# A change to a kernel

A Trainium2 kernel in raw Bass. Each change is traced through the code before it is run; then its result is given, and at the end why.

## The inputs

From the reference program:

~~~python
D_MODEL = 1024
BATCH = 1
SEQ = 512
DEPTH = 1
CHUNK = 64
MIX_WIDTH = D_MODEL
HG_WIDTH = MIX_WIDTH // 2
CONV_WIDTH = MIX_WIDTH - HG_WIDTH
HG_EXPAND = 128
HG_HEADS = HG_WIDTH // HG_EXPAND
HG_DK = HG_EXPAND
HG_DV = HG_WIDTH // HG_HEADS
CONV_K = 3
N_MEM = 256
XA_HEADS = 4
XA_HEAD_DIM = D_MODEL // XA_HEADS
D_FF = ((8 * D_MODEL // 3 + 255) // 256) * 256
IN_COLS = 4 * HG_WIDTH + 3 * CONV_WIDTH
EPS = 1e-6
kernel_name = "hymba_hgrn2_shortconv_macaron_block"
_drawn_inputs = setup_inputs
def setup_inputs(seed: int = 0) -> dict:
    key = jax.random.key(seed)
    ks = iter(jax.random.split(key, 32))
    def nrm(shape, scale):
        return jax.random.normal(next(ks), shape, jnp.float32) * scale
    def gain(shape):
        return 1.0 + nrm(shape, 0.02)
    L = DEPTH
    return {
        "x": nrm((BATCH, SEQ, D_MODEL), 1.0),
        "mem": nrm((BATCH, N_MEM, D_MODEL), 1.0),
        "ffn1_norm": gain((L, D_MODEL)),
        "ffn1_w_gu": nrm((L, D_MODEL, 2 * D_FF), D_MODEL ** -0.5),
        "ffn1_w_down": nrm((L, D_FF, D_MODEL), D_FF ** -0.5),
        "mix_norm": gain((L, D_MODEL)),
        "w_in": nrm((L, D_MODEL, IN_COLS), D_MODEL ** -0.5),
        "lb_logits": nrm((DEPTH + 1, HG_WIDTH), 0.5),
        "hg_norm": gain((L, HG_DV)),
        "conv_w": nrm((L, CONV_K, CONV_WIDTH), CONV_K ** -0.5),
        "conv_norm": gain((L, CONV_WIDTH)),
        "w_out": nrm((L, MIX_WIDTH, D_MODEL), MIX_WIDTH ** -0.5),
        "xa_norm": gain((L, D_MODEL)),
        "mem_norm": gain((L, D_MODEL)),
        "xa_wq": nrm((L, D_MODEL, D_MODEL), D_MODEL ** -0.5),
        "xa_wkv": nrm((L, D_MODEL, 2 * D_MODEL), D_MODEL ** -0.5),
        "xa_wo": nrm((L, D_MODEL, D_MODEL), D_MODEL ** -0.5),
        "ffn2_norm": gain((L, D_MODEL)),
        "ffn2_w_gu": nrm((L, D_MODEL, 2 * D_FF), D_MODEL ** -0.5),
        "ffn2_w_down": nrm((L, D_FF, D_MODEL), D_FF ** -0.5),
        "final_norm": gain((D_MODEL,)),
    }
def setup_inputs(seed=0):
    import zlib
    import numpy as np
    out = dict(_drawn_inputs(seed))
    spreads = {}
    factors = {'ffn1_norm': 5.079,
     'lb_logits': 3.118,
     'hg_norm': 8.0,
     'conv_norm': 4.782,
     'xa_norm': 8.0,
     'mem_norm': 8.0,
     'ffn2_norm': 8.0,
     'final_norm': 2.952}
    for name, (base, spread) in spreads.items():
        noise = np.random.default_rng([zlib.crc32(name.encode()), seed]).standard_normal(out[name].shape)
        drawn = base * np.exp(spread * noise) if base else spread * noise
        out[name] = __import__('jax').numpy.asarray(drawn.astype(out[name].dtype))
    for name, factor in factors.items():
        out[name] = (out[name] * factor).astype(out[name].dtype)
    return out
~~~

## The kernel

This version passes the check below. Parts that the changes do not touch are left out, as marked.

~~~python
import concourse.bass as bass
from concourse import mybir
from contextlib import ExitStack
D = 1024
T = 512
KC = D // 128
FF = 2816
FC = FF // 128
HEADS = 4
CC = 4
M = 256
XH = 4
CHUNK = 128
NCH = T // CHUNK
TT = T // 128
EPS = 1e-6
HALVES = [slice(0, T // 2), slice(T // 2, T)]
SLOTS = 4
UNIT = 1024
DOWN_SPLIT = [8, 8, 6]
# ... lines 21 to 23 left out
U_FFN1 = 0
N_UP = 2 * FC
N_DOWN = KC * len(DOWN_SPLIT)
# ... lines 27 to 43 left out
U_WO = _u
U_FFN2 = U_WO + KC
U_DOWN2 = U_FFN2 + N_UP
NU = U_DOWN2 + N_DOWN
NF = 20
PRE = [6, 4]
ST = [NF - n for n in PRE]
# ... lines 51 to 57 stand in the diff
               ("hgn", 1), ("convn", CC), ("convw", 3 * CC), ("lb", 2 * HEADS)):
    PARAMS[_n] = _at
    _at += _w
NPAR = _at
HEAD_START = [1, 7, 12, 17]
HEAD_STEPS = [("A", 0), ("L", 0), ("L", 1), ("L", 2), ("K", 0), ("Q", 0), ("S", 0), ("O", 0), ("N", 0)]
STEPS = [[(kind, h, a) for h in range(HEADS) for r, (kind, a) in enumerate(HEAD_STEPS)
# ... lines 65 to 67 left out
def block_kernel(nc, w_all, x_t, mem_t, params, consts_mask, ident_d, out):
# ... lines 69 to 74 left out
    MULT, ADD, SUB = ALU.mult, ALU.add, ALU.subtract
    ctx = ExitStack()
    with ctx:
        def sb(name, shape, dt=f32, where=ctx):
            return where.enter_context(nc.sbuf_tensor(name, shape, dt))
# ... lines 80 to 87 stand in the diff
        rstd = sb("rstd", [128, T])
        acc = sb("acc", [128, T])
        sq = sb("sq", [128, 2, T])
        gbuf = sb("gbuf", [128, 2, T])
        ubuf = sb("ubuf", [128, 2, T])
        convV, lf = ubuf[:, 0, :], ubuf[:, 1, :]
        half_tanh = gbuf[:, 0, :]
# ... lines 95 to 125 stand in the diff
        mix_mem = ExitStack()
        qb = sb("qb", [128, 2, T], f32, mix_mem)
        fb = sb("fb", [128, 2, T], f32, mix_mem)
        gb = sb("gb", [128, 2, T], f32, mix_mem)
        V = sb("V", [128, TT, 512], f32, mix_mem)
# ... lines 131 to 133 left out
        attn = sb("attn", [128, TT, 128], f32, mix_mem)
        eb = sb("eb", [128, T], f32, mix_mem)
        kd = sb("kd", [128, T], f32, mix_mem)
        kdT = sb("kdT", [128, TT, 128], f32, mix_mem)
        S = sb("S", [128, NCH - 1, 128], f32, mix_mem)
# ... lines 139 to 164 left out
        bank = [ctx.enter_context(nc.psum_tensor(f"bank{i}", [128, 512], f32)) for i in range(4)]
        score_bank = [ctx.enter_context(nc.psum_tensor(f"score{i}", [128, 512], f32)) for i in range(2)]
        o_bank = ctx.enter_context(nc.psum_tensor("o_bank", [128, 512], f32))
        n_bank = ctx.enter_context(nc.psum_tensor("n_bank", [128, 512], f32))
        E_bank = [score_bank[0][:, 0:Q], bank[3][:, 0:Q]]
# ... lines 170 to 190 left out
        hi_ready = sem("hi_ready")
        lo_ready = sem("lo_ready")
        unit_used = sem("unit_used")
# ... lines 194 to 202 left out
        hid_new = sem("hid_new")
        hid_hi = sem("hid_hi")
# ... lines 205 to 250 left out
        r1_done = sem("r1_done")
# ... lines 252 to 318 left out
        def _(sp):
            sp.dma_start(par[:, :], params).then_inc(par_loaded, 16)
# ... lines 321 to 329 left out
            def whole(first, last):
                with sp.Fori(first // SLOTS, last // SLOTS) as i:
                    for c in range(SLOTS):
                        sp.wait_ge(lo_ready, i * SLOTS + (c - SLOTS + 1))
                        sp.dma_start(raw[:, c, :], w_all[bass.ds(i * SLOTS + c, 1), :, :].rearrange("a p n -> p (a n)"))\
                          .then_inc(raw_loaded[c], 16)
            def pairs(u0, which):
                for j in range(ST[which]):
                    u, p = u0 + 2 * (PRE[which] + j), j % 2
                    if j < 2:
                        sp.wait_ge(lo_ready, u - 2)
# ... lines 341 to 345 left out
                    sp.dma_start(raw[:, 2 * p, :], w_all[u, :, :]).then_inc(raw_loaded[2 * p], 16)
                    sp.dma_start(a22[p], w_all[u + 1, :, T:2 * T]).then_inc(a22_loaded[p], 16)
                for c in range(SLOTS):
                    if c % 2 == 0:
                        sp.wait_ge(sums_made, ST[0] * which + ST[which] - 1 + c // 2)
                    sp.dma_start(raw[:, c, :], w_all[u0 + P_UNIT + c, :, :]).then_inc(raw_loaded[c], 16)
            whole(SLOTS, 2 * PRE[0])
            pairs(U_FFN1, 0)
            whole(U_FFN1 + P_UNIT + SLOTS, U_FFN2 + 2 * PRE[1])
            pairs(U_FFN2, 1)
            whole(U_FFN2 + P_UNIT + SLOTS, NU)
            for h in range(2):
                for m in range(0, KC, 2):
                    sp.wait_ge(out_new, KC // 2 * h + m // 2 + 1)
                    sp.dma_start(out[m:m + 2, :, HALVES[h]].rearrange("a p t -> p a t"), x[:, m:m + 2, HALVES[h]])\
                      .then_inc(out_stored, 16)
# ... lines 362 to 371 stand in the diff
                    for c in range(SLOTS):
                        pool.wait_ge(hi_ready, i * SLOTS + (c + 1))
                        lo(c)
            def add_up(u0, which, j):
                p = j % 2
                u = u0 + 2 * (PRE[which] + j) + 1
                pool.wait_ge(raw_loaded[u % SLOTS], u // SLOTS * 16)
                pool.dma_start(raw[:, 2 * p + 1, :], w_all[u, :, :], accum_op=ADD).then_inc(up_added[p], 16)
            def pairs(u0, which):
                for j in range(ST[which]):
                    add_up(u0, which, j)
                pool.wait_ge(lo_ready, u0 + P_UNIT)
# ... lines 384 to 397 stand in the diff
            def ahead_loop(first, i4, c):
                u = first + c + SLOTS
# ... lines 400 to 406 stand in the diff
                nc.scalar.activation(sq[:, n % 2, :], src, ACT.Square).then_inc(sq_ready, 1)
            def new_x(phase, m, qn, split=True, i=None):
                xs = x[:, m, :] if i is None else x[:, bass.ds(i * 4 + m, 1), :].rearrange("p a t -> p (a t)")
                if i is None:
                    act.wait_ge(group_read, X_GROUP[phase] + m + 5)
                if split:
# ... lines 413 to 418 left out
                    nc.scalar.activation(dst, xs, ACT.Copy, scale=gcol).then_inc(x_hi, 1)
# ... lines 420 to 423 left out
            def link(ins):
                own[0] += 1
                ins.then_inc(act_step, 1)
# ... lines 427 to 433 left out
            def ffn(norm, which):
                u0, g0, hb = (U_FFN1, G_UP1, 0) if which == 0 else (U_FFN2, G_UP2, FC)
                n0 = ST[0] * which
                pre, st, old = PRE[which], ST[which], OLD[which]
                def silu(j):
                    act.wait_ge(group_read, g0 + 2 * j + 5)
                    nc.scalar.activation(gbuf[:, j % 2, :], gbuf[:, j % 2, :], ACT.Silu).then_inc(silu_ready, 1)
                def silu_new(j):
                    act.wait_ge(unit_used, u0 + 2 * j + 1)
                    if j < old + 2:
                        act.wait_ge(hid_new, OLD[0] * which + j - 1)
                    nc.scalar.activation(gbuf[:, j % 2, :], bank[(g0 + 2 * j) % 4][:, :], ACT.Silu).then_inc(silu_ready, 1)
                def x_split(i):
# ... lines 447 to 449 left out
                    else:
                        act.wait_ge(unit_used, u0 + 2 * old)
                    nc.scalar.activation(xh[:, 2 * i:2 * i + 2, :], xn[:, 2 * i:2 * i + 2, :], ACT.Copy).then_inc(xn_hi, 1)
                def t_split(o):
                    act.wait_ge(t_new, 4 * which + o + 1)
                    nc.scalar.activation(t_h[o], t_f[o], ACT.Copy).then_inc(t_hi, 1)
                def a22_split(p, at, used):
                    act.wait_ge(a22_loaded[p], at)
                    act.wait_ge(unit_used, used)
                    nc.scalar.activation(a22_h[p], a22[p], ACT.Copy).then_inc(a22_hi, 1)
                def g2_split(u, at, used):
# ... lines 461 to 467 stand in the diff
                    us = u0 + 2 * (pre + j)
                    act.wait_ge(sums_made, n + 1)
                    act.wait_ge(unit_used, u + us)
                    nc.scalar.activation(sum_h, sums, ACT.Copy).then_inc(sums_hi, 1)
                    act.wait_ge(r1_done, n + 1)
                    nc.scalar.activation(p1[p], E_bank[p], ACT.Copy).then_inc(p1_kept, 1)
                    if i is None:
                        ahead(us - 2)
                    else:
                        ahead_loop(us - 2, u, 0)
                    if j < st - 1:
                        at = 16 * ((j + 1) // 2 + 1 + ST[0] // 2 * which)
                        g2_split(us + 3, at if i is None else i * 16 + at, u + us)
                    else:
                        ahead(us - 1)
# ... lines 483 to 490 stand in the diff
                    nc.scalar.activation(v2, E_bank[p], ACT.Copy).then_inc(v2_kept, 1)
                    act.wait_ge(gate_made, n + 1)
                    nc.scalar.activation(gbuf[:, p, :], gbuf[:, p, :], ACT.Silu).then_inc(silu_ready, 1)
# ... lines 494 to 500 stand in the diff
                inverse_root(norm, rstd[:, :], n_bank[:, :], D)
                ahead(u0)
                if which == 0:
                    silu(0)
                    ahead(u0 + 1)
                    ahead(u0 + 2)
                    silu(1)
                    ahead(u0 + 3)
                    ahead(u0 + 4)
                    ahead(u0 + 5)
# ... lines 511 to 524 left out
                else:
# ... lines 526 to 531 left out
                    ahead(u0 + 3)
# ... lines 533 to 535 left out
                    ahead(u0 + 4)
                    g2_split(u0 + 2 * pre + 1, 16 * (1 + ST[0] // 2 * which), u0 + 6)
                    a22_split(0, 16 * (1 + ST[0] // 2 * which), u0 + 5)
                    silu_new(3)
                with act.Fori(0, (st - 2) // 2) as i:
                    pair(0, i)
                    pair(1, i)
# ... lines 543 to 548 stand in the diff
                    hid_split(n)
                silu_new(NF)
                ahead(up)
                for n in range(5, 8):
                    hid_split(n)
                ahead(up + 1)
                for n in range(8, NF // 2):
                    hid_split(n)
                hid_last(NF)
                silu_new(NF + 1)
                ahead(up + 2)
# ... lines 560 to 588 left out
            for k in range(KC):
                ks = slice(128 * k, 128 * k + 128)
                if k > 0:
                    act.wait_ge(piece_loaded[k], 16)
                    ins = nc.scalar.activation(wh[:, :, ks], raw[:, :, ks], ACT.Copy)
                    if k < KC - 1:
                        ins.then_inc(piece_hi, 1)
                    else:
                        ins.then_inc(hi_ready, SLOTS)
                act.wait_ge(x_loaded[k], 16)
                nc.scalar.activation(xh[:, k, :], x[:, k, :], ACT.Copy, scale=pcol("ffn1", k)).then_inc(x_hi, 1)
# ... lines 600 to 604 left out
            nc.scalar.activation(lbs[:, 1:3, :], lbs[:, 1:3, :], ACT.Exp).then_inc(lb_exp, 1)
# ... lines 606 to 678 left out
            for kind, i in XA_ORDER + [("T", 3), ("O", 3)]:
# ... lines 680 to 703 left out
                if kind == "O":
                    act.wait_ge(n_done, N["O", i] + 1)
                    for d, bk in enumerate((o_bank, n_bank)):
                        nc.scalar.activation(cat_h[:, 2 * i + d, :], bk[:, :], ACT.Copy).then_inc(cat_hi, 1)
# ... lines 708 to 713 left out
            for h, bk in enumerate((n_bank, o_bank)):
                act.wait_ge(x_half, h + 1)
                nc.scalar.activation(sq[:, 1, HALVES[h]], x[:, KC - 1, HALVES[h]], ACT.Square).then_inc(sq_half, 1)
                act.wait_ge(n_done, N["final"] + h + 1)
                link(nc.scalar.activation(rstd[:, HALVES[h]], bk[:, HALVES[h]], ACT.Ln, bias=eps, scale=1.0 / D))
                nc.scalar.activation(rstd[:, HALVES[h]], rstd[:, HALVES[h]], ACT.Exp, scale=-0.5).then_inc(rms_ready, 1)
        @block.vector
        def _(dve):
            steps = [0]
            def link(ins):
                steps[0] += 1
                ins.then_inc(dve_step, 1)
# ... lines 726 to 733 left out
            V_.memset(cols[:, :], 0.0).then_inc(c21_read, 2)
            dve.wait_ge(piece_loaded[0], 16)
            V_.tensor_copy(wh[:, :, 0:128], raw[:, :, 0:128]).then_inc(first_hi, 1)
# ... lines 737 to 741 left out
            V_.tensor_tensor(lbs[:, 2, :], l1, lbs[:, 0, :], SUB).then_inc(lb_diff, 1)
# ... lines 743 to 769 left out
            def update_x(m, g, u, scale, i=None, nd=1):
                off = 0 if i is None else i * 4
                xs = x[:, m, :] if i is None else x[:, bass.ds(i * 4 + m, 1), :].rearrange("p a t -> p (a t)")
                dve.wait_ge(unit_used, (0 if i is None else i * (4 * nd)) + (u + nd * (m + 1)))
                V_.scalar_tensor_tensor(out=xs, in0=bank[(g + m) % 4][:, :], scalar=scale, in1=xs,
                                        op0=MULT, op1=ADD).then_inc(group_read, 1)
            def ffn(norm, which):
                u0, g0, hb = (U_FFN1, G_UP1, 0) if which == 0 else (U_FFN2, G_UP2, FC)
                n0 = ST[0] * which
                pre, st, old = PRE[which], ST[which], OLD[which]
                def gate(j):
                    dve.wait_ge(unit_used, u0 + 2 * j + 1)
                    V_.tensor_tensor(gbuf[:, j % 2, :], bank[(g0 + 2 * j) % 4][:, :], rstd[:, :], MULT)\
                        .then_inc(group_read, 1)
                def up(j):
                    dve.wait_ge(unit_used, u0 + 2 * j + 2)
                    V_.scalar_tensor_tensor(out=ubuf[:, j % 2, :], in0=bank[(g0 + 2 * j + 1) % 4][:, :], scalar=-1.0,
                                            in1=rstd[:, :], op0=MULT, op1=MULT).then_inc(group_read, 1)
# ... lines 788 to 794 stand in the diff
                    V_.scalar_tensor_tensor(out=dst, in0=bank[(g0 + 2 * j + 1) % 4][:, :], scalar=-1.0,
                                            in1=gbuf[:, j % 2, :], op0=MULT, op1=MULT).then_inc(group_read, 2)
                def x_norm(k):
                    V_.scalar_tensor_tensor(out=xn[:, k, :], in0=x[:, k, :], scalar=pcol(norm, k), in1=rstd[:, :],
                                            op0=MULT, op1=MULT).then_inc(xn_new, 1)
                def x_low(i):
                    dve.wait_ge(xn_hi, 4 * which + i + 1)
                    two = slice(2 * i, 2 * i + 2)
                    V_.tensor_tensor(xl[:, two, :], xn[:, two, :], xh[:, two, :].bitcast(f32), SUB).then_inc(xn_lo, 2)
                B11, B12, B21, B22 = xn[:, 0:4, 0:Q], xn[:, 0:4, Q:T], xn[:, 4:8, 0:Q], xn[:, 4:8, Q:T]
                def t_make(o):
                    if o == 0:
                        dve.wait_ge(xn_new, KC * which + KC)
                        ins = V_.tensor_tensor(t_f[0], B11, B12, SUB)
                    elif o == 1:
                        dve.wait_ge(t_new, 4 * which + 1)
                        ins = V_.scalar_tensor_tensor(out=t_f[1], in0=t_f[0], scalar=-1.0, in1=B22, op0=MULT, op1=SUB)
                    elif o == 2:
                        ins = V_.tensor_tensor(t_f[2], B22, B12, SUB)
                    else:
                        dve.wait_ge(t_new, 4 * which + 2)
                        ins = V_.scalar_tensor_tensor(out=t_f[3], in0=t_f[1], scalar=-1.0, in1=B21, op0=MULT, op1=SUB)
                    ins.then_inc(t_new, 1)
                def t_low(o):
                    dve.wait_ge(t_hi, 4 * which + o + 1)
                    V_.tensor_tensor(t_l[o], t_f[o], t_h[o].bitcast(f32), SUB).then_inc(t_lo, 1)
# ... lines 821 to 827 stand in the diff
                    V_.tensor_tensor(sums[:, 0:T], raw[:, 2 * p + 1, T:2 * T], raw[:, 2 * p, 0:T], ADD).then_inc(s2_made, 1)
                    dve.wait_ge(s2_made, n + 1)
                    V_.tensor_tensor(sums[:, T:2 * T], sums[:, 0:T], raw[:, 2 * p, T:2 * T], ADD).then_inc(sums_made, 1)
                def a22_low(p, n):
                    dve.wait_ge(a22_hi, n + 1)
                    V_.tensor_tensor(a22_l[p], a22[p], a22_h[p].bitcast(f32), SUB).then_inc(a22_lo, 1)
                def sums_low(n):
# ... lines 835 to 841 stand in the diff
                    dve.wait_ge(unit_used, u + (u0 + 2 * (pre + j) + 2))
                    dve.wait_ge(p5_kept, n + 1)
                    V_.tensor_tensor(ubuf[:, p, Q:T], E_bank[p], p5, ADD).then_inc(c22_read, 1)
                def hid22(j, i, n):
                    p = j % 2
                    dve.wait_ge(c22_read, n + 1)
                    dve.wait_ge(silu_ready, n + (hb - n0 + pre + 1))
                    V_.tensor_tensor(hid_part(j, i, 1), ubuf[:, p, Q:T], gbuf[:, p, Q:T], MULT)
                def hid21(j, i, n):
                    p = j % 2
                    dve.wait_ge(r4_done, n + 1)
                    ins = V_.tensor_tensor(hid_part(j, i, 0), E_bank[p], gbuf[:, p, 0:Q], MULT)
                    if j < st - 1:
                        ins.then_inc(c21_read, 1)
                    else:
                        ins.then_inc(group_read, 2)
                def c11(j, n, u):
                    p = j % 2
                    dve.wait_ge(unit_used, u + (u0 + 2 * (pre + j) + 1))
                    dve.wait_ge(p1_kept, n + 1)
                    ins = V_.tensor_tensor(gbuf[:, p, 0:Q], b_bank[p], p1[p], ADD)
                    if j == st - 1:
                        ins.then_inc(group_read, 2 * st - 2)
                def c12(j, n):
# ... lines 866 to 868 left out
                    V_.tensor_tensor(gbuf[:, p, Q:T], c_bank[p], v2, ADD).then_inc(gate_made, 1)
                def pair(j, i=None):
# ... lines 871 to 878 left out
                    us = u0 + 2 * (pre + j) + 2
# ... lines 880 to 888 left out
                if which == 0:
                    gate(0)
                    dve.wait_ge(lo_ready, u0 + SLOTS)
# ... lines 892 to 914 left out
                    up(3)
                    hid_old(3)
                    for o in range(1, 4):
                        t_make(o)
# ... lines 919 to 925 stand in the diff
                else:
                    x_norm(0)
                    x_norm(1)
                    gate(0)
                    up(0)
                    for k in range(2, 6):
                        x_norm(k)
                    dve.wait_ge(lo_ready, u0 + SLOTS)
# ... lines 934 to 941 left out
                    up(1)
# ... lines 943 to 945 left out
                    t_make(1)
                    unit_low(u0 + 7)
                    t_make(2)
# ... lines 949 to 960 stand in the diff
                    pair(2, i)
                pair(st - 1)
                c22(st - 1, n0 + st - 1, 0)
                hid22(st - 1, None, n0 + st - 1)
                clear()
# ... lines 966 to 972 stand in the diff
                    V_.tensor_tensor(hid(j)[1], ubuf[:, j % 2, :], hid(j)[0].bitcast(f32), SUB).then_inc(hid_lo, 1)
                for n in range(5):
                    hid_low(n)
                hid_direct(NF, ubuf[:, NF % 2, :])
                for n in range(5, NF // 2):
                    hid_low(n)
                hid_last(NF)
                hid_direct(NF + 1, ubuf[:, (NF + 1) % 2, :])
                hid_last(NF + 1)
                gd = g0 + N_UP
# ... lines 983 to 991 left out
            for k in range(KC):
# ... lines 993 to 997 left out
                else:
                    dve.wait_ge(hi_ready, SLOTS)
                ins = V_.tensor_tensor(wl[:, :, ks], raw[:, :, ks], wh[:, :, ks].bitcast(f32), SUB)
                if k < KC - 1:
                    ins.then_inc(piece_lo, 1)
                else:
                    ins.then_inc(lo_ready, SLOTS)
                dve.wait_ge(x_hi, k + 1)
                V_.scalar_tensor_tensor(out=xl[:, k, :], in0=x[:, k, :], scalar=pcol("ffn1", k),
                                        in1=xh[:, k, :].bitcast(f32), op0=MULT, op1=SUB).then_inc(x_lo, 1)
# ... lines 1008 to 1015 left out
            V_.tensor_scalar(lbs[:, 6, :], lbs[:, 5, :], -1.0, 1.0, MULT, ADD).then_inc(lb_ready, 1)
# ... lines 1017 to 1026 left out
            def differences(h, a):
# ... lines 1028 to 1037 left out
                V_.tensor_tensor(xx[:, :, 0, :], mid, bb[:, :, 0, :], SUB).then_inc(diff_ready, 1)
# ... lines 1039 to 1062 left out
            def step(kind, h, a):
# ... lines 1064 to 1102 left out
                if kind == "S":
                    dve.wait_ge(n_done, N["S", h] + 1)
                    for c in range(NCH - 1):
                        u = n_bank[:, 128 * c:128 * c + 128]
                        if c == 0:
                            ins = V_.tensor_copy(S[:, 0, :], u)
                        else:
                            ins = V_.scalar_tensor_tensor(out=S[:, c, :], in0=S[:, c - 1, :],
# ... lines 1111 to 1188 left out
            for m in range(KC):
# ... lines 1190 to 1196 left out
                for k in range(2 * (m - 2), 2 * (m - 1)) if 2 <= m < 6 else ():
                    dve.wait_ge(mem_hi, k + 1)
                    V_.tensor_tensor(ml[:, k, :], memf[:, k, :], mh[:, k, :].bitcast(f32), SUB).then_inc(mem_lo, 1)
# ... lines 1200 to 1204 left out
            for kind, i in XA_ORDER + [("T", 3), ("O", 3)]:
                if kind == "q":
                    g = XG["q", i]
                    dve.wait_ge(unit_used, XU["q", i] + 1)
                    V_.tensor_tensor(gbuf[:, i % 2, :], bank[g % 4][:, :], rstd[:, :], MULT).then_inc(group_read, 1)
                    dve.wait_ge(q_hi, i + 1)
                    slot = (i // 2) % 2
                    V_.tensor_tensor(qhl[:, slot, 1, i % 2, :], gbuf[:, i % 2, :], qhl[:, slot, 0, i % 2, :].bitcast(f32),
                                     SUB).then_inc(q_lo, 1)
                if kind == "vx":
                    for t in range(2):
                        cs = slice(512 * i, 512 * i + 512)
                        dve.wait_ge(kv_hi, KC + 2 * i + t + 1)
                        V_.tensor_tensor(vxl[:, t, cs], bank[(XG["vx", i] + t) % 4][:, :],
                                         vxh[:, t, cs].bitcast(f32), SUB).then_inc(group_read, 1)
                if kind == "S":
# ... lines 1221 to 1225 left out
                    dve.wait_ge(p_exp, TT * (i + 1))
# ... lines 1227 to 1244 left out
            for h in range(2):
                if h == 0:
                    dve.wait_ge(half_done, 1)
                else:
                    dve.wait_ge(unit_used, NU)
# ... lines 1250 to 1259 left out
                xs = x[:, KC - 2, HALVES[h]]
                V_.tensor_tensor(xs, xs, inv, MULT)
                xs = x[:, KC - 1, HALVES[h]]
# ... lines 1263 to 1265 left out
        def _(pe):
            def product(out_, a, b_, first, last):
                nc.tensor.matmul(out_, a[0], b_[0], start=first, stop=False)
                nc.tensor.matmul(out_, a[0], b_[1], start=False, stop=False)
# ... lines 1270 to 1275 stand in the diff
                pe.wait_ge(group_read, g + 1)
                for k in range(KC):
                    if x_phase is not None:
                        pe.wait_ge(x_lo, KC * x_phase + k + 1)
                    if ready is not None:
                        pe.wait_ge(ready[0], ready[1] + k + 1)
                    last = product(bank[g % 4][:, 0:cols_], wpair(slot, 128 * k, 128 * k + 128),
# ... lines 1283 to 1285 left out
                last.then_inc(unit_used, 1)
# ... lines 1287 to 1305 left out
            def ffn(which, norm, qn):
# ... lines 1307 to 1309 left out
                pre, st, old = PRE[which], ST[which], OLD[which]
                if which == 0:
# ... lines 1312 to 1330 left out
                    pe.wait_ge(lo_ready, SLOTS)
                    pe.wait_ge(x_lo, KC)
                    for c in range(SLOTS):
# ... lines 1334 to 1336 left out
                        last.then_inc(unit_used, 1)
                else:
                    for ks in (range(KC - 1), range(KC - 1, KC)):
                        for c in range(2):
                            pe.wait_ge(lo_ready, u0 + c + 1)
# ... lines 1342 to 1346 left out
                            if k == KC - 1:
                                last.then_inc(unit_used, 1)
# ... lines 1349 to 1356 left out
                def seven(out_, a, at, b_, cols_, first):
                    for k in range(4):
                        ks = slice(at + 128 * k, at + 128 * k + 128)
                        bh, bl = b_[0][:, k, cols_], b_[1][:, k, cols_]
                        nc.tensor.matmul(out_, a[0][:, ks], bh, start=first and k == 0, stop=False, skip_group_check=True)
                        nc.tensor.matmul(out_, a[0][:, ks], bl, start=False, stop=False, skip_group_check=True)
                        last = nc.tensor.matmul(out_, a[1][:, ks], bh, start=False, stop=k == 3, skip_group_check=True)
                    return last
                lower, upper = (xh[:, 0:4, :], xl[:, 0:4, :]), (xh[:, 4:8, :], xl[:, 4:8, :])
                left, right, every = slice(0, Q), slice(Q, T), slice(0, Q)
                def tt(o):
                    return t_h[o], t_l[o]
                def first_product(j, n, u):
                    p = j % 2
                    pe.wait_ge(lo_ready, u + (u0 + 2 * (pre + j) + 1))
# ... lines 1372 to 1383 stand in the diff
                    pe.wait_ge(t_lo, 4 * which + 1)
                    seven(c_bank[p], g2, T, tt(0), every, True).then_inc(r5_done, 1)
                    pe.wait_ge(sums_lo, n + 1)
                    pe.wait_ge(p1_kept, n + 1)
                    pe.wait_ge(t_lo, 4 * which + 2)
                    seven(E_bank[p], g3, 0, tt(1), every, False).then_inc(r6_done, 1)
                    pe.wait_ge(p5_kept, n + 1)
                    seven(c_bank[p], g3, T, upper, right, False).then_inc(r3_done, 1)
                    pe.wait_ge(v2_kept, n + 1)
                    pe.wait_ge(t_lo, 4 * which + 3)
                    seven(E_bank[p], g2, 0, tt(2), every, False).then_inc(unit_used, 1)
# ... lines 1395 to 1401 left out
                    seven(E_bank[p], (a22_h[p], a22_l[p]), 0, tt(3), every, False).then_inc(r4_done, 1)
# ... lines 1403 to 1410 left out
                ud, gd, nd = u0 + N_UP, g0 + N_UP, len(DOWN_SPLIT)
                def down(m, i=None):
                    pe.wait_ge(group_read, (0 if i is None else i * 4) + (gd + m + 1))
                    j = 0
                    for c, n in enumerate(DOWN_SPLIT):
                        u = ud + m * nd + c
                        pe.wait_ge(lo_ready, (0 if i is None else i * (4 * nd)) + (u + 1))
# ... lines 1418 to 1423 left out
                        last.then_inc(unit_used, 1)
# ... lines 1425 to 1431 left out
                for h in range(2):
                    pe.wait_ge(group_read, gd + KC + h)
                    j = 0
                    for c, n in enumerate(DOWN_SPLIT):
                        u = ud + (KC - 1) * nd + c
# ... lines 1437 to 1443 stand in the diff
                                final_sum(0)
                        if h == 1:
                            last.then_inc(unit_used, 1)
                    if h == 0:
                        last.then_inc(half_done, 1)
            def final_sum(h):
# ... lines 1450 to 1452 left out
                bk = (n_bank, o_bank)[h][:, HALVES[h]]
                nc.tensor.matmul(bk, ones[:, :], acc[:, HALVES[h]], start=True, stop=False)
                pe.wait_ge(sq_half, h + 1)
                nc.tensor.matmul(bk, ones[:, :], sq[:, 1, HALVES[h]], start=False, stop=True).then_inc(n_done, 1)
# ... lines 1457 to 1460 left out
            def step(kind, h, a):
                if kind in ("L", "K", "Q"):
                    first = {"L": 2 * a - 2, "K": 4, "Q": 6}[kind]
# ... lines 1464 to 1480 left out
                if kind == "Q":
# ... lines 1482 to 1484 left out
                    n_wait(("Q", h))
# ... lines 1486 to 1489 left out
                if kind == "S":
                    pe.wait_ge(kdT_ready, h + 1)
                    pe.wait_ge(group_read, G_V + TT + 4)
# ... lines 1493 to 1516 left out
            for at, (kind, c) in enumerate(MIX_SLOTS):
                u = U_MIX + at
                if kind == "v":
                    pe.wait_ge(lo_ready, u + 1)
# ... lines 1521 to 1641 left out
            together(U_WO, G_WO, {0: xa_steps(("T", 2), ("S", 3)), 1: xa_steps(("O", 2)),
                                  2: xa_steps(("T", 3)), 3: xa_steps(("O", 3))}, KC)
# ... lines 1644 to 1647 left out
def _pack_weights(w):
# ... lines 1649 to 1654 left out
    for u0, gu, down in ((U_FFN1, w["ffn1_w_gu"][0], w["ffn1_w_down"][0]), (U_FFN2, w["ffn2_w_gu"][0], w["ffn2_w_down"][0])):
# ... lines 1656 to 1659 left out
        for m in range(KC):
            whole, at = cols128(down, m), 0
# ... lines 1662 to 1666 left out
    first = {"q": 0, "f": 4, "g": 12, "B": 16, "C": 20, "u": 24}
    for at, (kind, c) in enumerate(MIX_SLOTS):
# ... lines 1669 to 1677 left out
    for half in range(2):
# ... lines 1679 to 1710 left out
~~~

## The check

Each version is built for the chip and then run in the instruction-level simulator with its race detector on. The run must end, and the outputs must be finite and agree with the reference within bounds. A version can fail by a data race, a semaphore race, a deadlock, NaN or inf, wrong values, a read of memory that it has not written, or a refusal by the build. The simulator fills memory that was never written with NaN and refuses most reads of bytes that still belong to an earlier tile.

## Change 1, to the kernel above

~~~diff
--- before.py
+++ after.py
@@ -51,7 +51,9 @@
 OLD = [n - 2 for n in PRE]
 P_UNIT = 2 * NF
 Q = T // 2
-TILES = 26 + NF
+HID = 26
+APART = 48
+HID_AT = HID * T + 128
 PARAMS = {}
 _at = 0
 for _n, _w in (("ffn1", KC), ("mix", KC), ("xa", KC), ("ffn2", KC), ("final", KC), ("mem", KC),
@@ -80,8 +82,25 @@
         def sem(name):
             return ctx.enter_context(nc.semaphore(name))
         raw = sb("raw", [128, SLOTS, UNIT])
-        wh = sb("wh", [128, SLOTS, UNIT], f32r)
-        wl = sb("wl", [128, SLOTS, UNIT], f32r)
+        par = sb("par", [128, NPAR])
+        wh_both = sb("wh", [128, APART + SLOTS * UNIT], f32r)
+        lbs = sb("lbs", [128, 8, HEADS])
+        few = sb("few", [128, 2])
+        cols = sb("cols", [128, TT])
+        sb("room_wl", [128, 32])
+        wl_both = sb("wl", [128, APART + SLOTS * UNIT], f32r)
+        def slots(z, first):
+            return z[:, first:first + SLOTS * UNIT].rearrange("p (s n) -> p s n", s=SLOTS)
+        wh, wl = slots(wh_both, APART), slots(wl_both, APART)
+        wh_apart, wl_apart = slots(wh_both, 0), slots(wl_both, 0)
+        def for_256(u):
+            return any(at <= u < to for at, to in ((U_FFN1 + 2 * PRE[0], U_FFN1 + P_UNIT),
+                                                   (U_FFN2 + 2 * PRE[1], U_FFN2 + P_UNIT),
+                                                   (NU - len(DOWN_SPLIT), NU)))
+        def unit_hi(u):
+            return (wh_apart if for_256(u) else wh)[:, u % SLOTS, :]
+        def unit_lo(u):
+            return (wl_apart if for_256(u) else wl)[:, u % SLOTS, :]
         x = sb("x", [128, KC, T])
         xh = sb("xh", [128, KC, T], f32r)
         xl = sb("xl", [128, KC, T], f32r)
@@ -95,31 +114,31 @@
         ones = sb("ones", [128, 128])
         ident = sb("ident", [128, 128])
         masks = sb("masks", [128, MASK_COLS], u8)
-        par = sb("par", [128, NPAR])
-        lbs = sb("lbs", [128, 8, HEADS])
-        few = sb("few", [128, 2])
+        sb("room_zf", [128, 112])
         eps, one = few[:, 0:1], few[:, 1:2]
-        cols = sb("cols", [128, TT])
         ffn_mem = ExitStack()
-        zf = sb("zf", [128, TILES * T], f32, ffn_mem)
+        zf = sb("zf", [128, HID_AT + NF * T], f32, ffn_mem)
         ffn_mem.close()
-        zr = sb("zr", [128, TILES * T], f32r, ffn_mem)
+        zr = sb("zr", [128, HID_AT + NF * T], f32r, ffn_mem)
         ffn_mem.close()
         def tiles(z, first, n=1):
             return z[:, first * T:(first + n) * T]
+        def held(z, first, n=1):
+            return z[:, first * T + 128 - APART:(first + n) * T + 128 - APART]
+        def hidden(z, first, n=1):
+            return z[:, HID_AT + first * T:HID_AT + (first + n) * T]
         def by_k(ap):
             return ap.rearrange("p (k t) -> p k t", k=4)
         t_h = [by_k(tiles(zr, 2 * o, 2)) for o in range(4)]
         t_l = [by_k(tiles(zr, 8 + 2 * o, 2)) for o in range(4)]
         t_f = [by_k(tiles(zf, 8 + 2 * o, 2)) for o in range(4)]
-        sum_h, sum_l = tiles(zr, 16, 2), tiles(zr, 18, 2)
-        a22_h, a22_l = [tiles(zr, 20 + p) for p in range(2)], [tiles(zr, 22 + p) for p in range(2)]
-        a22 = [tiles(zf, 24 + p) for p in range(2)]
-        HID = 26
-        xn = tiles(zf, HID + NF - KC, KC).rearrange("p (k t) -> p k t", k=KC)
+        sum_h, sum_l = held(zr, 16, 2), held(zr, 18, 2)
+        a22_h, a22_l = [held(zr, 20 + p) for p in range(2)], [held(zr, 22 + p) for p in range(2)]
+        a22 = [held(zf, 24 + p) for p in range(2)]
+        xn = hidden(zf, NF - KC, KC).rearrange("p (k t) -> p k t", k=KC)
         def hid(j):
             if j < NF:
-                return tiles(zr, j), tiles(zr, HID + j)
+                return tiles(zr, j), hidden(zr, j)
             return tiles(zr, NF + 2 * (j - NF)), tiles(zr, NF + 2 * (j - NF) + 1)
         cat_h = sb("cat_h", [128, KC, T], f32r)
         cat_l = sb("cat_l", [128, KC, T], f32r)
@@ -362,10 +381,10 @@
             sp.wait_ge(out_stored, 16 * KC)
         @block.gpsimd
         def _(pool):
-            def lo(slot):
-                for k in range(0, KC, 2):
+            def lo(slot, h=wh, l=wl, pieces=KC):
+                for k in range(0, pieces, 2):
                     two = slice(128 * k, 128 * k + 256)
-                    ins = nc.gpsimd.tensor_tensor(wl[:, slot, two], raw[:, slot, two], wh[:, slot, two].bitcast(f32), SUB)
+                    ins = nc.gpsimd.tensor_tensor(l[:, slot, two], raw[:, slot, two], h[:, slot, two].bitcast(f32), SUB)
                 ins.then_inc(lo_ready, 1)
             def whole(first, last):
                 with pool.Fori(first // SLOTS, last // SLOTS) as i:
@@ -384,14 +403,22 @@
             pairs(U_FFN1, 0)
             whole(U_FFN1 + P_UNIT, U_FFN2 + SLOTS)
             pairs(U_FFN2, 1)
-            whole(U_FFN2 + P_UNIT, NU)
+            whole(U_FFN2 + P_UNIT, NU - SLOTS)
+            for u in range(NU - SLOTS, NU):
+                pool.wait_ge(hi_ready, u + 1)
+                if for_256(u):
+                    lo(u % SLOTS, wh_apart, wl_apart)
+                else:
+                    lo(u % SLOTS, pieces=DOWN_SPLIT[-1])
         @block.scalar
         def _(act):
             def hi(u):
                 slot = u % SLOTS
                 act.wait_ge(raw_loaded[slot], u // SLOTS * 16)
-                act.wait_ge(unit_used, u + 1 - SLOTS)
-                nc.scalar.activation(wh[:, slot, :], raw[:, slot, :], ACT.Copy).then_inc(hi_ready, 1)
+                nearer = for_256(u + 1 - SLOTS) and not for_256(u)
+                wide = 128 * DOWN_SPLIT[-1] if u == NU - SLOTS else UNIT
+                act.wait_ge(unit_used, u + 1 - SLOTS + nearer)
+                nc.scalar.activation(unit_hi(u)[:, 0:wide], raw[:, slot, 0:wide], ACT.Copy).then_inc(hi_ready, 1)
             def ahead(u):
                 if u + SLOTS < NU:
                     hi(u + SLOTS)
@@ -400,7 +427,7 @@
                 slot = u % SLOTS
                 act.wait_ge(raw_loaded[slot], i4 * (16 // SLOTS) + 16 * (u // SLOTS))
                 act.wait_ge(unit_used, i4 + (u + 1 - SLOTS))
-                nc.scalar.activation(wh[:, slot, :], raw[:, slot, :], ACT.Copy).then_inc(hi_ready, 1)
+                nc.scalar.activation(unit_hi(u), raw[:, slot, :], ACT.Copy).then_inc(hi_ready, 1)
             def square(src, n):
                 if n >= 2:
                     act.wait_ge(sq_added, n - 1)
@@ -461,7 +488,7 @@
                     slot = u % SLOTS
                     act.wait_ge(up_added[slot // 2], at)
                     act.wait_ge(unit_used, used)
-                    nc.scalar.activation(wh[:, slot, :], raw[:, slot, :], ACT.Copy).then_inc(hi_ready, 1)
+                    nc.scalar.activation(wh_apart[:, slot, :], raw[:, slot, :], ACT.Copy).then_inc(hi_ready, 1)
                 def pair(j, i=None):
                     p = j % 2
                     n, u = (n0 + j, 0) if i is None else (i * 2 + (n0 + j), i * 4)
@@ -483,8 +510,6 @@
                     if j < st - 1:
                         at = 16 * ((j + 1) // 2 + 1 + ST[0] // 2 * which)
                         a22_split(1 - p, at if i is None else i * 16 + at, u + (us + 1))
-                    else:
-                        ahead(us)
                     act.wait_ge(r5_done, n + 1)
                     nc.scalar.activation(p5, c_bank[p], ACT.Copy).then_inc(p5_kept, 1)
                     act.wait_ge(r6_done, n + 1)
@@ -494,7 +519,7 @@
                 def hid_split(n):
                     if n == NF // 2 - 1:
                         act.wait_ge(group_read, g0 + P_UNIT + 4)
-                    nc.scalar.activation(tiles(zr, 2 * n, 2), tiles(zf, HID + 2 * n, 2), ACT.Copy).then_inc(hid_hi, 2)
+                    nc.scalar.activation(tiles(zr, 2 * n, 2), hidden(zf, 2 * n, 2), ACT.Copy).then_inc(hid_hi, 2)
                 def hid_last(j):
                     act.wait_ge(group_read, g0 + 2 * j + 2 + 4)
                     nc.scalar.activation(hid(j)[0], ubuf[:, j % 2, :], ACT.Copy).then_inc(hid_hi, 1)
@@ -543,6 +568,7 @@
                 pair(st - 2)
                 pair(st - 1)
                 up = u0 + P_UNIT
+                ahead(up - 2)
                 ahead(up - 1)
                 act.wait_ge(r4_done, n0 + st)
                 for n in range(5):
@@ -788,7 +814,7 @@
                 def hid_old(j):
                     dve.wait_ge(group_read, g0 + 2 * j + 2 + 4)
                     dve.wait_ge(silu_ready, hb + j + 1)
-                    V_.tensor_tensor(tiles(zf, HID + j), ubuf[:, j % 2, :], gbuf[:, j % 2, :], MULT).then_inc(hid_new, 1)
+                    V_.tensor_tensor(hidden(zf, j), ubuf[:, j % 2, :], gbuf[:, j % 2, :], MULT).then_inc(hid_new, 1)
                 def hid_direct(j, dst):
                     dve.wait_ge(unit_used, u0 + 2 * j + 2)
                     dve.wait_ge(silu_ready, hb + j + 1)
@@ -821,7 +847,7 @@
                 def unit_low(u, off=None):
                     slot = u % SLOTS
                     dve.wait_ge(hi_ready, u + 1 if off is None else off + (u + 1))
-                    V_.tensor_tensor(wl[:, slot, :], raw[:, slot, :], wh[:, slot, :].bitcast(f32), SUB).then_inc(lo_ready, 1)
+                    V_.tensor_tensor(unit_lo(u), raw[:, slot, :], unit_hi(u).bitcast(f32), SUB).then_inc(lo_ready, 1)
                 def sums_make(p, n, refill=True):
                     if refill:
                         dve.wait_ge(sums_lo, n)
@@ -835,7 +861,7 @@
                     dve.wait_ge(sums_hi, n + 1)
                     V_.tensor_tensor(sum_l, sums, sum_h.bitcast(f32), SUB).then_inc(sums_lo, 1)
                 def hid_part(j, i, half):
-                    at = (HID + pre + j) * T + Q * half
+                    at = HID_AT + (pre + j) * T + Q * half
                     return zf[:, at:at + Q] if i is None else zf[:, bass.ds(i * (2 * T) + at, Q)]
                 def c22(j, n, u):
                     p = j % 2
@@ -919,7 +945,7 @@
                     unit_low(u0 + 10)
                     t_low(0)
                     t_low(1)
-                    hid_direct(4, tiles(zf, HID + 4))
+                    hid_direct(4, hidden(zf, 4))
                     unit_low(u0 + 11)
                     t_low(2)
                     t_low(3)
@@ -949,12 +975,12 @@
                     t_make(3)
                     for o in range(4):
                         t_low(o)
-                    hid_direct(2, tiles(zf, HID + 2))
+                    hid_direct(2, hidden(zf, 2))
                 unit_low(u0 + 2 * pre)
                 unit_low(u0 + 2 * pre + 1)
                 sums_make(0, n0, False)
                 a22_low(0, n0)
-                hid_direct(pre - 1, tiles(zf, HID + pre - 1))
+                hid_direct(pre - 1, hidden(zf, pre - 1))
                 pair(0)
                 with dve.Fori(0, (st - 2) // 2) as i:
                     pair(1, i)
@@ -966,7 +992,7 @@
                 hid21(st - 1, None, n0 + st - 1)
                 def hid_low(n):
                     dve.wait_ge(hid_hi, hb + 2 * n + 2)
-                    V_.tensor_tensor(tiles(zr, HID + 2 * n, 2), tiles(zf, HID + 2 * n, 2),
+                    V_.tensor_tensor(hidden(zr, 2 * n, 2), hidden(zf, 2 * n, 2),
                                      tiles(zr, 2 * n, 2).bitcast(f32), SUB).then_inc(hid_lo, 2)
                 def hid_last(j):
                     dve.wait_ge(hid_hi, hb + j + 1)
@@ -1270,6 +1296,8 @@
                 return nc.tensor.matmul(out_, a[1], b_[0], start=False, stop=last)
             def wpair(slot, lo, hi_):
                 return wh[:, slot, lo:hi_], wl[:, slot, lo:hi_]
+            def wpair_256(slot, lo, hi_):
+                return wh_apart[:, slot, lo:hi_], wl_apart[:, slot, lo:hi_]
             def group(u, g, x_phase=None, src=(xh, xl), cols_=T, ready=None, release=None):
                 slot = u % SLOTS
                 pe.wait_ge(lo_ready, u + 1)
@@ -1372,12 +1400,12 @@
                     pe.wait_ge(c21_read, n + (1 - which))
                     if p == 1:
                         pe.wait_ge(group_read, g0 + 2 * pre + 4)
-                    seven(E_bank[p], (wh[:, 2 * p, :], wl[:, 2 * p, :]), 0, lower, left, True).then_inc(r1_done, 1)
+                    seven(E_bank[p], (wh_apart[:, 2 * p, :], wl_apart[:, 2 * p, :]), 0, lower, left, True).then_inc(r1_done, 1)
                 def pair(j, i=None):
                     p = j % 2
                     n, u = (n0 + j, 0) if i is None else (i * 2 + (n0 + j), i * 4)
-                    g1 = wh[:, 2 * p, :], wl[:, 2 * p, :]
-                    g2 = wh[:, 2 * p + 1, :], wl[:, 2 * p + 1, :]
+                    g1 = wh_apart[:, 2 * p, :], wl_apart[:, 2 * p, :]
+                    g2 = wh_apart[:, 2 * p + 1, :], wl_apart[:, 2 * p + 1, :]
                     g3 = sum_h, sum_l
                     seven(b_bank[p], g1, T, upper, left, True).then_inc(unit_used, 1)
                     pe.wait_ge(lo_ready, u + (u0 + 2 * (pre + j) + 2))
@@ -1437,7 +1465,7 @@
                         if h == 0:
                             pe.wait_ge(lo_ready, u + 1)
                         for k in range(n):
-                            last = product(bank[(gd + KC - 1 + h) % 4][:, HALVES[h]], wpair(u % SLOTS, 128 * k, 128 * k + 128),
+                            last = product(bank[(gd + KC - 1 + h) % 4][:, HALVES[h]], wpair_256(u % SLOTS, 128 * k, 128 * k + 128),
                                            (hid(j)[0][:, HALVES[h]], hid(j)[1][:, HALVES[h]]), j == 0, j == FC - 1)
                             j += 1
                             if h == 1 and j == 6:
~~~

### Trace

1. The hunks in order.
- Constants: `HID`, `APART = 48` and `HID_AT = 13440` replace `TILES`.
- Allocation: `wh`/`wl` become 4144-column tensors with two views, 48 columns apart. `par`, `lbs`, `few`, `cols` move and two `room_` tensors appear. `for_256`, `unit_hi` and `unit_lo` choose a view.
- `zf`/`zr` gain 128 columns. Sums and a22 tiles shift by 80, hidden tiles by 128.
- Pool: `lo` takes views and pieces, and the last four units are unrolled.
- ACT: `hi` gains `nearer` and `wide`; `ahead_loop` and `g2_split` change view. `ahead(us)` leaves the last pair and becomes `ahead(up - 2)` after it.
- DVE: `unit_low` changes view, and hidden tiles are renamed.
- PE: pair weights read the apart view, as does the last down group through `wpair_256`.

2. Geometry of the views. Near slot s is [48+1024s, 1072+1024s); apart slot s is [1024s, 1024s+1024). A near write therefore touches the first 48 columns of apart slot s+1, and an apart write touches the last 48 of near slot s-1. Every change of view needs one extra neighbour checked.

3. Unit alignment. FFN blocks hold 44+24 = 68 units. The mixer has 3584/128 = 28, and its output 8; attention has 8+16+8. The sum before FFN2 is 136, a multiple of four. The `first // SLOTS` loop bounds agree. So FFN1 unit 12 and unit `U_FFN2 + 8` sit in slot 0, `up` sits in slot 0, and NU-4 sits in slot 0.

4. Entering pairs in FFN1. Unit 12, apart slot 0 [0,1024), meets only near slot 0, unit 8; `unit_used >= 9` covers it. Unit 13, apart slot 1, also meets the tail of near slot 0 (unit 8); its same-slot predecessor 9 is required, so 8 is done too. Unit 14 meets 9 and 10, unit 15 meets 10 and 11; each time the older neighbour is already counted. For FFN2, `g2_split(u0 + 2 * pre + 1, ..., u0 + 6)` loads u0+9 after u0+5 was used, which is right. The matching FFN1 call is left out.

5. Inside the loops, does a static view hold for every trip? `ahead_loop(us - 2, u, 0)` names unit us+2. For trip 0 that is u0+2*pre+2 or +4, apart. The last trip's j = st-3 loads pair st-2's unit, still apart. `pair(st-2)` reaches up-2 through `ahead`, also apart. The view never flips within the loop.

6. Leaving pairs. `hi(up)`, near slot 0 [48,1072), meets apart slot 1, unit up-3. `for_256(up - 3)` is true and `for_256(up)` false, so the wait is `up+1-4+1 = up-2`, which means up-3 is used. `hi(up+1)` needs up-1, covering up-2. `hi(up+2)` needs up, covering up-1. `hi(up+3)` has `nearer` 0 but already waits for up, and near slot 3 has no successor. `wl` follows through `hi_ready`. The Trainium skill's TensorE page says matmuls complete in program order, so each increment covers earlier reads of its unit.

7. Can those stronger waits deadlock? In ACT's last pair, `ahead(us - 2)` needs up-2, already awaited by `unit_used, u + us`. `ahead(us - 1)` needs up-1, which PE gives after `seven(b_bank[p], g1, T, upper, left, True)`, the first product of its pair and before any wait on p5 or v2. Count up comes only after `v2_kept`; an `ahead(us)` left before p5 would have hung. The new place follows `pair(st - 1)`, when p5 and v2 have been kept, so PE can reach `unit_used` up. The order of conversions remains up, up+1, up+2, up+3, matching Pool's order.

8. Raw supply for the moved conversion: SP refills raw slots 2 and 3 after the last `sums_made`, which precedes p5. No later ACT instruction is required for it.

9. The final units. NU-4 is near slot 0; NU-3, NU-2, NU-1 are apart slots 1, 2, 3. Does apart slot 1 [1024,2048) destroy NU-4's tail? NU-4 is the third piece of group m = 6, with n = 6: 768 columns, at [48,816). `wide = 128 * DOWN_SPLIT[-1]` and `pieces=DOWN_SPLIT[-1]` keep both writers inside 768. No overlap remains. The older unit NU-8 in near slot 0 is covered because NU-3 waits for count NU-6.

10. Pool at the end: `whole(U_FFN2 + P_UNIT, NU - SLOTS)` is a whole number of fours, then u = NU-4..NU-1 wait `hi_ready` u+1 and give one `lo_ready` each. The total stays NU. PE's split group uses units ud+21, +22, +23 = NU-3..NU-1, exactly those apart, with `wpair_256`; m = 6 uses the near view for NU-4.

11. The ACT down loop is left out. The indexing `i * 4 + m` means four outputs a trip, and the last output is done separately by halves. One trip reaches at most ud+15, below NU-4 = ud+20. A second trip inside FFN2 would not fit the separate ending, but that line is not printed.

12. Scratch layout. Sums occupy [8272,10320), a22_h/l [10320,12368), a22 [12368,13392), hidden from 13440. These are disjoint, and t tiles end at 8192. The extra-unit tiles 20 to 23 are [10240,12288), so tile 20 newly touches the last 80 columns of `sum_l`. Is `sum_l` still read? Its last reader is `seven(c_bank[p], g3, T, upper, right, False)`, before the r4 product; ACT's `act.wait_ge(r4_done, n0 + st)` precedes every `hid_split` and `hid_last`. DVE's own accesses to sums and a22 fed those products. Closed, with tiles 16 to 19 likewise.

13. `hid_part` uses `HID_AT + (pre + j) * T` and steps 2T per trip, the same origin as `hidden`. `xn` is the last eight hidden tiles in both old and new layouts. Reader and writer names agree.

14. The a22 DMA for FFN2 overlays attention memory. It waits at least `lo_ready` u-2 = U_FFN2+6, so unit U_FFN2+5 has been converted, for which U_FFN2+1 was used by PE; that lies after the output projection which reads `cat`. The shift of 80 columns stays behind this. Memory prefetch waits for the mixer region are left out.

15. Space. Six 16384-byte buffers and 16384 of rstd, acc, sq, gbuf, ubuf give 114688. View excess 384, par 292, lbs 128, few 8, cols 16, rooms 128+448, ones and ident 1024: 117116. `zf` is 23680*4 = 94720, giving 211836 against about 212,800. That leaves about 1,000 for masks and padding. `MASK_COLS` is unseen but counted in single bytes, so a few hundred would fit. The mixer's total cannot be formed. `ffn_mem.close()` lets `zr` and `cat_h` reuse the region.

16. Operands: the views are plain slices rearranged by partition, free steps of 1024, 4-byte aligned. Partition counts and matmul widths are unchanged. `room_` tensors are never read.

17. Forecast: a pass. The riskiest access is the near write at `up+2` over apart slot 3's head, closed by `unit_used >= up` from `nearer` and by moving the call after the pair. What stays open is the space margin and the left-out prefetch lines.

Verdict before the run: it passes the check (chance of passing: 85 in 100).

### Result

The version passed the check. It also gave the right result on a Trainium2 chip.

## Why change 1 passed

A near version failed with a data race:

~~~text
RaceCondition: Single-core race (core 0)
WRITE(wh) without proper synchronization with prior op READ(wh) which is Pool instruction #559, but this WRITE is only synchronized with Pool instructions through #547.
Prior Instruction I-521 :  PL TensorTensor out=[dt.float32r@wl_set+816:[[4144, 128], [1, 256]]] in=[dt.float32@raw_set+768:[[4096, 128], [1, 256]], dt.float32@wh_set+816:[[4144, 128], [1, 256]]] op=AluOpType.subtract  update:S[lo_ready]++1
Current Instruction I-1847 : ACT Activation wait:S[unit_used]>=198 out=[dt.float32r@wh_set+1024:[[4144, 128], [1, 1024]]] in=[dt.float32@raw_set+1024:[[4096, 128], [1, 1024]], 0, 1, 0] func=ActivationFunctionType.Copy  update:S[hi_ready]++1
~~~

From that version to this one:

~~~diff
--- before.py
+++ after.py
@@ -382,6 +382,6 @@
         @block.gpsimd
         def _(pool):
-            def lo(slot, h=wh, l=wl):
-                for k in range(0, KC, 2):
+            def lo(slot, h=wh, l=wl, pieces=KC):
+                for k in range(0, pieces, 2):
                     two = slice(128 * k, 128 * k + 256)
                     ins = nc.gpsimd.tensor_tensor(l[:, slot, two], raw[:, slot, two], h[:, slot, two].bitcast(f32), SUB)
@@ -410,5 +410,5 @@
                     lo(u % SLOTS, wh_apart, wl_apart)
                 else:
-                    lo(u % SLOTS)
+                    lo(u % SLOTS, pieces=DOWN_SPLIT[-1])
         @block.scalar
         def _(act):
@@ -417,6 +417,7 @@
                 act.wait_ge(raw_loaded[slot], u // SLOTS * 16)
                 nearer = for_256(u + 1 - SLOTS) and not for_256(u)
+                wide = 128 * DOWN_SPLIT[-1] if u == NU - SLOTS else UNIT
                 act.wait_ge(unit_used, u + 1 - SLOTS + nearer)
-                nc.scalar.activation(unit_hi(u), raw[:, slot, :], ACT.Copy).then_inc(hi_ready, 1)
+                nc.scalar.activation(unit_hi(u)[:, 0:wide], raw[:, slot, 0:wide], ACT.Copy).then_inc(hi_ready, 1)
             def ahead(u):
                 if u + SLOTS < NU:
~~~

The tightest place is the last change of view. Unit NU-4 (200, with NU = 204) is read through near slot 0, columns 48 to 1071 at full width. Unit NU-3 (201) is written through apart slot 1, columns 1024 to 2047. The two share 48 columns.

The near version's message names this pair. Pool's read at `wh_set+816`, 256 wide, covers 816 to 1071. ACT's write at `wh_set+1024` waits only `S[unit_used]>=198`, that is 201 + 1 - 4. Count 198 covers units up to 197, so it says nothing of Pool's subtraction for unit 200.

The wait stays as it was. Instead, `wide = 128 * DOWN_SPLIT[-1]` and `pieces=DOWN_SPLIT[-1]` cut ACT's copy and Pool's subtraction of unit 200 to 768 columns, 48 to 815, so nothing is shared. That loses no data, because unit 200 is the third piece of output 6, and `DOWN_SPLIT` gives that piece six blocks of 128.

The deciding rule is in the message: a write needs an ordering with every earlier read of the same bytes by another engine. In the near version the shared columns, as unit 200's, belong to a block that PE never multiplies, so harm on a chip is unlikely (not run). Leaving the FFN pairs, the near unit is copied at full width, so `nearer` adds one to the wait instead.

The trace in hindsight. The forecast was right, and step 9 decided it: NU-4 against apart slot 1, with `wide` and `pieces` holding "both writers inside 768". The near version raced in exactly that place. Steps 6 and 7 correctly closed the other change of view and the moved `ahead`. Step 11 rested on a left-out ACT loop, step 14 partly on left-out prefetch waits, and step 15 on the unseen `MASK_COLS`. The build and the pass settle the space doubt of step 15. For the loop and prefetch waits, the simulator found no race on its run, and the chip result was right.

To carry over. Where a change gives ring slots two views offset by a few columns, check at each switch of view the readers of the neighbouring slot on every engine, since a wait that frees the same slot need not cover the neighbour's newer unit. Cutting the access to the columns in use can remove the overlap without a new wait.
